# A change to a kernel

A Trainium2 kernel in raw Bass. Each change is traced through the code before it is run; then its result is given, and at the end why.

## The inputs

From the reference program:

~~~python
D_MODEL = 1024
BATCH = 1
SEQ = 512
DEPTH = 1
CHUNK = 64
Q_BLOCK = 128
HEAD_DIM = 64
N_DIFF_HEADS = 4
N_SB_HEADS = 8
DIFF_WIDTH = N_DIFF_HEADS * 2 * HEAD_DIM
SB_WIDTH = N_SB_HEADS * HEAD_DIM
MIX_WIDTH = DIFF_WIDTH + SB_WIDTH
IN_WIDTH = 3 * MIX_WIDTH
D_FF = 4 * D_MODEL
ROPE_THETA = 10000.0
NORM_EPS = 1e-6
N_MOD = 6
DEPTH_2 = 2
N_MIXERS = 2
EXPAND = 2
D_INNER = EXPAND * D_MODEL
CONV_WIDTH = 31
CONV_IN_PROJ = 3 * D_INNER
RET_HEADS = 4
RET_QK_DIM = D_MODEL // RET_HEADS
RET_V_DIM = D_INNER // RET_HEADS
RET_IN_PROJ = 2 * RET_HEADS * RET_QK_DIM + 2 * D_INNER
CHUNK_2 = 128
ROPE_BASE = 10000.0
EPS = 1e-6
N_CONV_LAYERS = (DEPTH_2 + 1) // 2
N_RET_LAYERS = DEPTH_2 // 2
_first_inputs = second_inputs
_narrow_inputs = second_inputs
M_HEADS = 8
M_DQK = 64
M_DV = 128
M_QK = M_HEADS * M_DQK
M_V = M_HEADS * M_DV
M_CONV = 4
S_HEADDIM = 64
S_INNER = D_MODEL
S_HEADS = S_INNER // S_HEADDIM
S_GROUPS = 4
S_STATE = 128
S_CONV = 4
D_FF_3 = 2752
FFN_CONV = 3
def setup_inputs(seed=0):
    out = dict(first_inputs(seed))
    for name, value in second_inputs(seed + 1).items():
        if name != "x":
            out[name + "_2"] = value
    for name, value in third_inputs(seed + 2).items():
        if name != "x":
            out[name + "_3"] = value
    return out
def setup_inputs(seed=0):
    import zlib
    import numpy as np
    out = dict(_drawn_inputs(seed))
    spreads = {}
    factors = {'mix_norm_g': 3.235, 'lambda_q1': 5.858, 'lambda_k2': 8.0, 'diff_subln_g': 4.43}
    for name, (base, spread) in spreads.items():
        noise = np.random.default_rng([zlib.crc32(name.encode()), seed]).standard_normal(out[name].shape)
        drawn = base * np.exp(spread * noise) if base else spread * noise
        out[name] = __import__('jax').numpy.asarray(drawn.astype(out[name].dtype))
    for name, factor in factors.items():
        out[name] = (out[name] * factor).astype(out[name].dtype)
    return out
~~~

## The kernel

This version passes the check below. Parts that the changes do not touch are left out, as marked.

~~~python
import math
from contextlib import ExitStack, contextmanager
import concourse.bass as bass
import numpy as np
from concourse import mybir
F32 = mybir.dt.float32
F32R = mybir.dt.float32r
I32 = mybir.dt.int32
ALU = mybir.AluOpType
ACT = mybir.ActivationFunctionType
AX_X = mybir.AxisListType.X
ds = bass.ds
P = 128
S = 512
# ... lines 15 to 17 left out
TW = 256
# ... lines 19 to 23 left out
CONV_K = 31
# ... lines 25 to 82 left out
def col(st, name, c, rows=P):
# ... lines 84 to 86 left out
def sems(nc, ctx, prefix, names):
    taken = {s.num for s in FINISHED}
    made = []
    for n in names.split():
        s = ctx.enter_context(nc.semaphore(f"{prefix}_{n}"))
        while s.num in taken:
            s = ctx.enter_context(nc.semaphore(f"{prefix}_{n}_instead_of_{s.num}"))
        made.append(s)
    CURRENT.extend(made)
    SEMS_OF.setdefault(id(ctx), []).extend(made)
    return made
class Part:
    def __init__(self, ctx):
        self.ctx, self.programs, self.inner = ctx, {}, []
# ... lines 101 to 110 left out
def meeting(nc, name):
    ctx = ExitStack()
    met, = sems(nc, ctx, name, "met")
# ... lines 114 to 142 left out
        before = meeting(nc, f"{name}{n}")
# ... lines 144 to 165 left out
def load_parts(nc, st, t):
    ctx = ExitStack()
    (cleared, const_in, rows_in, x_in, turned, params_out, xt_turned, x_out,
     lam_done, c_in, c_act, squares_in, first_rows_in) = sems(
# ... lines 170 to 174 left out
    moves, r, st.col0 = [], 0, {}
# ... lines 176 to 178 left out
        st.col0[name] = r
# ... lines 180 to 222 left out
    def _(act):
# ... lines 224 to 233 left out
        for c in range(KC):
            act.wait_ge(xt_turned, c + 1)
            act.activation(st.X[:, c, :], st.PS[:, c % 4, :], ACT.Copy).then_inc(x_out, 1)
# ... lines 237 to 263 left out
    def _(pe):
# ... lines 265 to 273 left out
        pe.transpose(st.PS[:, 7, 0:P], rows[:, 0, :], st.ident).then_inc(turned, 1)
    @part.vector
    def _(dve):
        for e, c in st.eps.items():
            ins = dve.memset(c, e)
        ins.then_inc(params_out, 1)
# ... lines 280 to 287 left out
    def _(act):
        act.wait_ge(turned, 2)
        act.activation(st.params[:, P:5 * P], st.PS[:, 4, :], ACT.Copy)
        act.activation(st.params[:, 5 * P:n_rows], st.PS[:, 5, 0:tail_rows], ACT.Copy).then_inc(params_out, 1)
# ... lines 292 to 308 left out
def modulation_parts(nc, st, t, c_act, first_turned, norm_sum):
    ctx = ExitStack()
# ... lines 311 to 313 left out
    landed = sems(nc, ctx, "ada", " ".join(f"landed{s}" for s in range(N)))
    free = sems(nc, ctx, "ada", " ".join(f"free{s}" for s in range(N)))
    asked, added, by_pe, later_added, later_summed = sems(
# ... lines 317 to 321 left out
    sums = st.A[:, 24:24 + len(by_dve), :].rearrange("p c (h n) -> p (c h) n", h=2)
# ... lines 323 to 434 left out
def norm_part(nc, st, name, src, width, eps, gain, shift=None, out=None, split=None, centre=False,
              silu=False, times=None, tmp=None, scratch=None, src_ready=None, banks=(4, 5), banks_free=None):
    ctx = ExitStack()
    n = len(src)
    squared, added, rstd_in, scaled = sems(nc, ctx, name, "squared added rstd scaled")
    total, centred = sems(nc, ctx, name, "total centred") if centre else [None, None]
    silued, timed = sems(nc, ctx, name, "silued timed") if silu else [None] * 2
    hi_in, lo_in = sems(nc, ctx, name, "hi lo") if split else [None, None]
# ... lines 443 to 465 left out
    def _(act):
# ... lines 467 to 479 left out
        def hi(c):
            if times:
                act.wait_ge(timed, c + 1)
            if shift and not silu and not out:
                act.activation(split[0][c], y[c], ACT.Identity, bias=shift[c]).then_inc(hi_in, 1)
            else:
                act.activation(split[0][c], y[c], ACT.Copy).then_inc(hi_in, 1)
        LAG = 3 if silu else 0
        for c in range(n + LAG):
            if c < n and (silu or split or shift_after):
                act.wait_ge(scaled, c + 1)
                if silu:
                    act.activation(y[c], y[c], ACT.Silu, bias=shift[c]).then_inc(silued, 1)
# ... lines 493 to 523 left out
def first_norm_parts(nc, st, src, eps, gain, shift, hi, lo, tmp, scratch, eps_in):
    ctx = ExitStack()
    squared, added, rstd_in, scaled, hi_in, lo_in = sems(nc, ctx, "n1", "squared added rstd scaled hi lo")
    sums, apply = Part(ctx), Part(ExitStack())
# ... lines 528 to 544 left out
    def _(act):
        for c in range(KC):
            act.wait_ge(scaled, c + 1)
            act.activation(hi[c], tmp[c], ACT.Identity, bias=shift[c]).then_inc(hi_in, 1)
# ... lines 549 to 562 left out
class EarlyNorm:
    def __init__(self, nc, st, name, src_seg, eps, gain, split, shift=None, inner=None, scratch=19):
        self.nc, self.st, self.src, self.eps, self.gain, self.split = nc, st, src_seg, eps, gain, split
        self.shift, self.inner = shift, inner
        self.ctx = ExitStack()
        (self.raw_hi, self.raw_lo, self.squared, self.added, self.total, self.rstd_in, self.made, self.hi_in,
         self.lo_in) = sems(
# ... lines 570 to 572 left out
        if inner:
            self.mixed, self.gained, self.rescaled = sems(nc, self.ctx, name, "mixed gained rescaled")
# ... lines 575 to 582 left out
        self.sums = [st.PS[:, 6 + k, :] for k in range(n)]
        self.rstd = st.PS[:, 6, :]
        self.scales = [1.0] if not inner else [None, 1.0]
        src_seg.after = self.after_tile
# ... lines 587 to 597 left out
    def scalar(self, act):
        st, X = self.st, self.st.X
        def squares(c):
# ... lines 601 to 605 left out
            for k, out in enumerate(self.halves_of_squares(c)):
                ins = act.activation(out, X[:, c, :], ACT.Square,
                                     scale=self.inner[0][c] if self.inner and k == 0 else D ** -0.5)
            ins.then_inc(self.squared, 1)
        def raw(c):
            act.activation(self.RH[c], X[:, c, :], ACT.Copy, scale=self.gain[c]).then_inc(self.raw_hi, 1)
# ... lines 612 to 631 left out
        for c in range(8):
            act.wait_ge(self.made, c + 1)
            y = st.PS[:, 4 + c % 2, :]
            if self.shift:
                act.activation(self.split[0][c], y, ACT.Identity, bias=self.shift[c]).then_inc(self.hi_in, 1)
            else:
                act.activation(self.split[0][c], y, ACT.Copy).then_inc(self.hi_in, 1)
        for c in range(8 * bool(self.inner)):
            act.activation(X[:, c, :], X[:, c, :], ACT.Copy, scale=self.inner[3][c]).then_inc(self.gained, 1)
# ... lines 641 to 644 left out
    def after_tile(self, dve, i, p):
        for c in (4 * i + 2 * p, 4 * i + 2 * p + 1):
# ... lines 647 to 649 left out
            if c:
                dve.wait_ge(self.squared, c + 1)
                dve.drain()
                for a, q in zip(self.acc, self.halves_of_squares(c)):
                    ins = dve.tensor_tensor(a, q, a, ALU.add)
                ins.then_inc(self.added, 1)
    def vector(self, dve):
        st, X = self.st, self.st.X
# ... lines 658 to 660 left out
        if self.inner:
# ... lines 662 to 664 left out
            dve.tensor_scalar(self.acc[1], self.sums[1], e, None, ALU.add).then_inc(self.mixed, 1)
# ... lines 666 to 699 left out
        st = self.st
# ... lines 701 to 715 left out
class CentredNorm:
    def __init__(self, nc, st, name, src_seg, eps, gain, bias, split=None, pre=None, scratch=None):
        self.st, self.src, self.gain, self.bias, self.split, self.pre = st, src_seg, gain, bias, split, pre
        self.eps = eps * pre[1] if pre else eps
        self.ctx = ExitStack()
        self.added, self.total, self.centred, self.squared, self.summed, self.rstd_in, self.scaled, self.hi_in, \
            self.lo_in = sems(nc, self.ctx, name, "added total centred squared summed rstd scaled hi lo")
        if pre:
            self.gained, = sems(nc, self.ctx, name, "gained")
            self.weight = eps ** 0.5
        scratch = st.spare if scratch is None else scratch
        spare = lambda k: scratch[:, k, :]
        self.acc, self.mean, self.rstd = spare(0), spare(1), spare(2)
        self.sq = [spare(3 + k) for k in range(4)]
        self.own = [spare(7), spare(9), spare(8), spare(9), spare(8), spare(9), spare(10), spare(11)]
        self.TOTAL, self.SUMSQ = st.PS[:, 4, :], st.PS[:, 5, :]
        src_seg.after = self.after_tile
# ... lines 733 to 738 left out
    def after_tile(self, dve, i, p):
        X = self.st.X
# ... lines 741 to 749 left out
    def tensor(self, pe):
# ... lines 751 to 757 left out
        if self.pre:
            for n, k in enumerate((0, 6, 7)):
                pe.matmul(self.SUMSQ, ones, self.own[k], start=(n == 0), stop=False)
        for c in range(KC):
            pe.wait_ge(self.squared, c + 1)
            pe.matmul(self.SUMSQ, ones, self.sq[c % 4], start=(c == 0 and not self.pre),
                      stop=(c == KC - 1)).then_inc(self.summed, 1)
    def scalar(self, act):
        st, X = self.st, self.st.X
# ... lines 767 to 769 left out
        for c in range(KC if self.pre else 0):
# ... lines 771 to 775 left out
            act.activation(X[:, c, :], X[:, c, :], ACT.Copy, scale=self.pre[0][c]).then_inc(self.gained, 1)
        for c in range(KC):
            act.wait_ge(self.centred, c + 1)
            if c >= 4:
                act.wait_ge(self.summed, c - 3)
            act.activation(self.sq[c % 4], X[:, c, :], ACT.Square).then_inc(self.squared, 1)
        act.wait_ge(self.summed, KC)
        act.activation(self.sq[0], self.SUMSQ, ACT.Ln, bias=st.eps_col(self.eps), scale=1.0 / D)
        act.drain()
        act.activation(self.rstd, self.sq[0], ACT.Exp, scale=-0.5).then_inc(self.rstd_in, 1)
        if not self.split:
            for c in range(KC):
                act.wait_ge(self.scaled, c + 1)
                act.activation(X[:, c, :], X[:, c, :], ACT.Identity, bias=self.bias[c]).then_inc(self.hi_in, 1)
            return
        for c in range(KC):
            act.wait_ge(self.scaled, c + 1)
            act.activation(self.split[0][c], X[:, c, :], ACT.Identity, bias=self.bias[c]).then_inc(self.hi_in, 1)
        for c in range(KC):
            act.wait_ge(self.lo_in, c + 1)
            act.activation(X[:, c, :], X[:, c, :], ACT.Identity, bias=self.bias[c])
    def vector(self, dve):
        X = self.st.X
# ... lines 799 to 805 left out
        def low(c):
            dve.wait_ge(self.hi_in, c + 1)
            dve.scalar_tensor_tensor(self.split[1][c], X[:, c, :], self.bias[c], self.split[0][c].bitcast(F32),
# ... lines 809 to 819 left out
def split_part(nc, st, name, src, hi, lo):
    ctx = ExitStack()
    made, hi_in, lo_in = sems(nc, ctx, name, "made hi lo")
# ... lines 823 to 825 left out
    def _(act):
        act.wait_ge(made, 1)
        for c in range(len(src)):
            act.activation(hi[c], src[c], ACT.Copy).then_inc(hi_in, 1)
# ... lines 830 to 833 left out
            dve.wait_ge(hi_in, c + 1)
            dve.tensor_tensor(lo[c], src[c], hi[c].bitcast(F32), ALU.subtract).then_inc(lo_in, 1)
    return part
class Phase:
    def __init__(self, col0, act=None, dve=None, order=None, takes=None, more=None, act_more=None, halves=None):
        self.col0, self.act, self.dve, self.more, self.act_more = col0, act, dve, more, act_more
        self.halves = halves
        self.order = order or ("act+dve" if act and dve else "act" if act else "dve")
        self.takes = takes
        self.stages = self.order in ("act+dve", "dve+act", "gate")
class Seg:
    def __init__(self, w, rhs, rounds, phases, stride=2 * TW, mode="features", row0=0, rows=D, width=TW, ready=None, pieces=None):
# ... lines 846 to 852 stand in the diff
                ph.takes = p
    def loads(self):
        return len(self.pieces) if self.pieces else 1 + (self.rows % P > 0)
    def posted_at(self, i, p):
        at = [q for q, ph in enumerate(self.phases) if ph.dve]
        return i * len(at) + (self.post0 + at.index(p) + 1)
    def staged_at(self, i, p):
        at = [q for q, ph in enumerate(self.phases) if ph.stages]
        return i * len(at) + (self.stage0 + at.index(p) + 1)
    def made_at(self, i, p):
        at = [q for q, ph in enumerate(self.phases) if ph.halves]
        return i * len(at) + (self.made0 + at.index(p) + 1)
    def result_ready(self, chunk):
        if self.made_by is not None:
            return self.posted, self.posted_at(chunk // 2, self.made_by)
        return self.posted, self.posted_at(chunk // 4, chunk // 2 % 2)
# ... lines 869 to 872 left out
    def all_ready(self, _):
        return self.posted, self.posted_at(self.rounds - 1, max(q for q, ph in enumerate(self.phases) if ph.dve))
# ... lines 875 to 881 left out
def seg_tiles(eng, seg, peel=False):
    q = len(seg.phases)
    if seg.after:
        for j in range(seg.rounds * q):
            yield seg.base + j, (seg.base + j) // 2, (seg.base + j) % 2, j // q, j % q
        return
    peel = peel or seg.early is not None
    if seg.rounds > 1:
        assert q % 2 == 0
        for p in range(q * peel):
            yield seg.base + p, (seg.base + p) // 2, (seg.base + p) % 2, 0, p
        with eng.Fori(int(peel), seg.rounds) as i:
            for p in range(q):
                yield i * q + (seg.base + p), i * (q // 2) + (seg.base + p) // 2, (seg.base + p) % 2, i, p
    else:
        for p in range(q):
            t = seg.base + p
            yield t, t // 2, t % 2, 0, p
def weights_sems(nc, name):
    ctx = ExitStack()
    return ctx, sems(nc, ctx, name, "landed0 landed1 acc_free0 acc_free1 split_done multiplied staged posted "
                                    "taken asked made rounded")
def weights_part(st, ctx, weight_sems, steps):
    landed, freed = weight_sems[0:2], weight_sems[2:4]
    split_done, multiplied, staged, posted, taken, asked, made, rounded = weight_sems[4:]
    base = stage0 = post = made0 = 0
    landings = [0, 0]
    for g in steps:
        if isinstance(g, Part):
            continue
        g.base, g.stage0, g.post0, g.posted, g.staged = base, stage0, post, posted, staged
# ... lines 913 to 927 left out
        before = sum((g.base + q) % 2 == slot for q in range(p))
# ... lines 929 to 939 left out
    def among_products(pe, g, j, ks):
# ... lines 941 to 949 left out
        for k in ks:
            for b, m in blocks:
                for n, (w, x) in enumerate(((wh, hi), (wh, lo), (wl, hi))):
# ... lines 953 to 956 left out
    def among_take(act, g, j):
# ... lines 958 to 961 left out
        ins = ph.act(act, acc_of(0), i, p)
        ins.then_inc(staged if ph.stages else freed[slot], 1)
        if ph.stages:
            act.drain().then_inc(freed[slot], 1)
    for g in steps:
        if not isinstance(g, Part) and g.among:
            g.products = lambda pe, j, ks, g=g: among_products(pe, g, j, ks)
# ... lines 969 to 972 left out
    def _(sp):
        def seg(g):
            full, rem = divmod(g.rows, P)
            body = g.w[g.row0:g.row0 + full * P, :].rearrange("(k p) n -> p k n", p=P)
            for t, turn, slot, i, p in seg_tiles(sp, g):
# ... lines 978 to 989 left out
                if g.beside_load:
                    g.beside_load(sp, i, p)
        run(steps, "sync", sp, seg)
    @part.vector
    def _(dve):
        def seg(g):
            if not any(ph.dve for ph in g.phases):
                if g.early:
                    dve.wait_ge(multiplied, g.base + SLOTS + 1)
                    g.early.take(dve, acc_of(g.base % 2))
                return
            for t, turn, slot, i, p in seg_tiles(dve, g):
                ph = g.phases[p]
                early = g.early is not None and isinstance(t, int) and t == g.base
                acc = acc_of(slot)
                if early:
                    dve.wait_ge(multiplied, t + SLOTS + 1)
                    acc = g.early.take(dve, acc)
# ... lines 1008 to 1012 left out
                ins = ph.dve(dve, acc, i, p)
                if ph.halves:
                    ins.then_inc(made, 1)
                    hi, lo = (h[:, ds(i * 4 + 2 * p, 2), :] for h in ph.halves)
                    dve.wait_ge(rounded, g.made_at(i, p))
                    ins = dve.tensor_tensor(lo, st.stage[:, p, :, :], hi.bitcast(F32), ALU.subtract)
                ins.then_inc(posted, 1)
# ... lines 1020 to 1022 left out
                if g.after:
                    g.after(dve, i, p)
        run(steps, "vector", dve, seg)
    @part.gpsimd
    def _(pool):
        pool.nop().then_inc(split_done, SLOTS)
        def seg(g):
            full, rem = divmod(g.rows, P)
            parts = [(P, slice(0, full))] + ([(rem, slice(full, full + 1))] if rem else [])
            for t, turn, slot, i, p in seg_tiles(pool, g, peel=g.beside is not None):
# ... lines 1033 to 1039 left out
                for rows, k0, k1 in [(P, k, min(k + 2, full)) for k in range(0, full, 2)] + \
                        ([(rem, full, full + 1)] if rem else []):
                    k = slice(k0, k1)
                    ins = pool.tensor_tensor(st.Wl[0:rows, slot, k, 0:g.width],
                                             st.raw_slot(slot)[0:rows, k, 0:g.width],
                                             st.Wh[0:rows, slot, k, 0:g.width].bitcast(F32), ALU.subtract)
                ins.then_inc(split_done, 1)
                if g.beside:
                    g.beside(pool, i, p)
            if g.beside:
                g.beside(pool, g.rounds, 0)
        run(steps, "gpsimd", pool, seg)
    @part.tensor
    def _(pe):
        pe.nop().then_inc(multiplied, SLOTS)
        def seg(g):
            parts = kparts(g)
            for t, turn, slot, i, p in seg_tiles(pe, g):
                pe.wait_ge(split_done, t + SLOTS + 1)
                pe.wait_ge(freed[slot], turn + 1)
                acc = acc_of(slot)
                early = g.early if g.early is not None and isinstance(t, int) and t == g.base else None
                hi, lo = g.rhs
                wh, wl = st.Wh[:, slot], st.Wl[:, slot]
                if early:
                    early.tensor_shift(pe, wh, wl)
                blocks = [(b, min(P, g.width - b * P)) for b in range(2) if g.width > b * P] \
                    if g.mode != "tokens" else [(b, TW) for b in range(NB)]
                if g.mode == "tokens":
                    order = [(k, rows, b, m) for b, m in blocks for k, rows in parts]
# ... lines 1070 to 1075 stand in the diff
                        pe.wait_ge(early.raw_lo, k + 1)
                    elif g.ready and b == 0:
                        pe.wait_ge(*g.ready(k))
                    for n, (w, x) in enumerate(((wh, hi), (wh, lo), (wl, hi))):
                        if g.mode == "tokens":
                            out = acc[:, b // 2, (b % 2) * TW:(b % 2) * TW + TW]
                            lhs, rhs = x[0:rows, k, b * P:(b + 1) * P], w[0:rows, k, 0:TW]
                        else:
                            out = acc[0:m, b, :]
                            lhs, rhs = w[0:rows, k, b * P:b * P + m], x[0:rows, k, :]
                            if early:
                                rhs = (early.RH if x is hi else early.RL)[k]
                        mm = pe.matmul(out, lhs, rhs, start=(k == parts[0][0] and n == 0),
                                       stop=(k == parts[-1][0] and n == 2))
                mm.then_inc(multiplied, 1)
        run(steps, "tensor", pe, seg)
    @part.scalar
    def _(act):
        for s in range(SLOTS):
            act.nop().then_inc(freed[s], 1)
        def round_stage(g, ph, i, p):
            act.wait_ge(made, g.made_at(i, p))
            act.activation(ph.halves[0][:, ds(i * 4 + 2 * p, 2), :], st.stage[:, p, :, :],
                           ACT.Copy).then_inc(rounded, 1)
        def seg(g):
            if not any(ph.act or ph.halves for ph in g.phases):
                return
            for t, turn, slot, i, p in seg_tiles(act, g):
# ... lines 1104 to 1110 left out
                if ph.order == "dve+act":
                    act.wait_ge(posted, g.posted_at(i, p))
# ... lines 1113 to 1115 left out
                if g.early is not None and isinstance(t, int) and t == g.base:
                    act.wait_ge(g.early.made, g.early.first_made)
                    acc = g.early.first
                ins = ph.act(act, acc, i, p)
                ins.then_inc(staged if ph.stages else freed[slot], 1)
# ... lines 1121 to 1126 left out
        run(steps, "scalar", act, seg)
    return part
def to_chunks(st, c0, func=ACT.Copy, scale=1.0, step=4):
# ... lines 1130 to 1132 left out
def to_tokens(view):
    def act(e, acc, i, p):
        return e.activation(view[:, :, ds(i * (2 * TW) + p * TW, TW)],
                            acc.rearrange("p b (h n) -> p (b h) n", h=2), ACT.Copy)
# ... lines 1137 to 1145 left out
def add_to_x(st, gate=None, x_scale=1.0):
    def dve(e, acc, i, p):
        for b in range(2):
            x = st.X[:, ds(i * 4 + (2 * p + b), 1), :]
            a = acc[:, b:b + 1, :]
            if gate is not None:
                ins = e.scalar_tensor_tensor(x, a, gate[:, ds(i * 4 + (2 * p + b), 1)], x, ALU.mult, ALU.add)
            else:
                ins = e.scalar_tensor_tensor(x, x, x_scale, a, ALU.mult, ALU.add)
        return ins
# ... lines 1156 to 1158 left out
def rope_parts(nc, st, t, tables_free, groups=((0, 4, 1), (5, 2, 6), (3, 7))):
    ctx = ExitStack()
    tables_in, rotated, by_sin, done = sems(nc, ctx, "rope", "tables_in rotated by_sin done")
    cos, sin = st.spare[:, 0, :], st.spare[:, 1, :]
# ... lines 1163 to 1165 left out
    SINED = lambda c: st.spare[:, 2 + ORDER.index(c) % 3, :]
    tables = Part(ctx)
    @tables.sync
    def _(sp):
        sp.wait_ge(*tables_free)
        sp.dma_start(st.spare[:, 0:2, :], t["rope"]).then_inc(tables_in, 16)
# ... lines 1172 to 1193 left out
def attention_part(nc, st, rope_done, hi, lo):
    ctx = ExitStack()
    (scored, maxed, exped, weighted, turned, wt_copied, summed, squared, ss_in, rstd_in, head_out) = sems(
        nc, ctx, "diff", "scored maxed exped weighted turned wt_copied summed squared ss rstd head_out")
    z_in, logged, sp_in, joined, suffixed, a_in, pv_done, pair_out, opened, hi_in, lo_in = sems(
        nc, ctx, "stick", "z logged softplus joined suffixed a pv pair_out opened hi lo")
    later_of, first_of = (lambda h: 2 * h + 1), (lambda h: 2 * h + 2)
    DH, SH, scale = DIFF_W // P, 8, 64 ** -0.5
# ... lines 1202 to 1204 left out
    SQ, LN, RSTD = st.A[:, 30, :], st.spare[:, 0, :], st.A[:, 31, :]
# ... lines 1206 to 1224 left out
    def _(pe):
# ... lines 1226 to 1245 left out
        def weigh(n):
# ... lines 1247 to 1253 left out
            if qb == NB - 1:
                mm.then_inc(summed, 1)
# ... lines 1256 to 1332 left out
    def _(act):
# ... lines 1334 to 1359 left out
        def copy_pair(c):
            act.wait_ge(pv_done, 2 * c + 2)
            act.activation(st.A[:, 12 + c, :], S_OUT, ACT.Copy).then_inc(pair_out, 1)
# ... lines 1363 to 1371 left out
        def copy_wt(n):
            act.wait_ge(turned, n + 1)
            w = (n % NB + 1) * P
            act.activation(WT(n)[:, 0:w], TURNED[:, 0:w], ACT.Copy).then_inc(wt_copied, 1)
        def head_square(h):
            act.wait_ge(summed, h + 1)
# ... lines 1378 to 1387 left out
        def high(c):
            if c < DH:
                act.wait_ge(head_out, c + 1)
            act.activation(hi[c], RESULT[c], ACT.Copy).then_inc(hi_in, 1)
# ... lines 1392 to 1496 left out
def rotary_parts(nc, st, t, memory_free, chunk_ready):
    ctx = ExitStack()
    pos_in, angled, sine = sems(nc, ctx, "rotary", "pos angled sine")
    R = lambda n: st.spare[:, n, :]
# ... lines 1501 to 1504 left out
    def _(sp):
        sp.wait_ge(*memory_free)
        sp.dma_start(posi, t["positions_2"].to_broadcast([P, S])).then_inc(pos_in, 16)
# ... lines 1508 to 1511 left out
        act.activation(half_sin, ang, ACT.Sin, scale=0.5).then_inc(sine, 1)
# ... lines 1513 to 1546 left out
def retention_part(nc, st, t):
    ctx = ExitStack()
    decay_in, scored, decayed, pv_done, copied, squared, added, ss_in, rstd_in, normed = sems(
        nc, ctx, "ret", "decay scored decayed pv copied squared added ss rstd normed")
    Dm = lambda h: st.spare[:, h, :]
    W = lambda h, b: st.spare[:, 4 + 4 * (h % 2) + b, :]
    SUM = lambda h: st.spare[:, 12 + h % 2, :]
    SQ = lambda h, e: st.spare[:, 14 + (3 * h + e) % 2, :] if e else SUM(h)
    O = lambda h, e: st.A[:, (2 * h, 2 * h + 1, 8 + 2 * h, 9 + 2 * h)[e], :]
    part, release = Part(ctx), Part(ExitStack())
    @part.sync
    def _(sp):
        sp.dma_start(st.spare[:, 0:4, :], t["decay"]).then_inc(decay_in, 16)
# ... lines 1560 to 1593 left out
    def _(act):
# ... lines 1595 to 1600 left out
        for h in range(RET_HEADS):
            if h >= 2:
                act.wait_ge(normed, 4 * (h - 1))
            for e in range(4):
# ... lines 1605 to 1608 left out
                act.activation(O(h, e), st.PS[:, 2 + e, :], ACT.Copy).then_inc(copied, 1)
# ... lines 1610 to 1613 left out
    def _(dve):
        dve.wait_ge(decay_in, 16)
        def decay(h, b):
# ... lines 1617 to 1620 left out
            dve.tensor_tensor(W(h, b)[:, 0:S - b * P], st.PS[:, n % 2, 0:S - b * P],
                              Dm(h)[:, 0:S - b * P], ALU.mult).then_inc(decayed, 1)
# ... lines 1623 to 1658 left out
def gates_parts(nc, st, rows_ready):
    ctx = ExitStack()
    biased, logged, scanned, turned, m_ready, floor_in = sems(nc, ctx, "gates", "biased logged scanned turned m floor")
# ... lines 1662 to 1695 left out
    def _(act):
# ... lines 1697 to 1700 left out
        act.activation(t1, t1, ACT.Exp, scale=-1.0)
        act.drain()
        act.activation(t1, t1, ACT.Ln, bias=1.0).then_inc(logged, 1)
        act.wait_ge(m_ready, 1)
        act.activation(floor, t2, ACT.Exp, scale=-1.0).then_inc(floor_in, 1)
# ... lines 1706 to 1715 left out
def mlstm_part(nc, st, beside, rows_beside):
    ctx = ExitStack()
    (scored, spread, exped, weighted, pv_done, kept, squared, measured, rstd_in, scaled, turned, head_out) = sems(
        nc, ctx, "ml", "scored spread exped weighted pv kept squared measured rstd scaled turned head_out")
    V = heads_with_one(st)
    W = lambda h, b: st.spare[:, 4 + 8 * (h % 2) + b, :]
    O = lambda h: st.A[:, 17 + h, :]
    negM = st.Bh[:, 0:2, :]
    SQ = lambda h, q: st.A[:, 25 + 2 * (h % 2), q * P:(q + 1) * P]
    table = lambda k: st.A[:, 26, 32 * k:32 * k + 32]
    SS, T, LN, R, FLOOR = (table(k) for k in range(5))
# ... lines 1727 to 1794 left out
    def _(act):
        def squares(h):
# ... lines 1797 to 1799 left out
            for q in range(NB):
                ins = act.activation(SQ(h, q), O(h)[:, q * P:(q + 1) * P], ACT.Square,
                                     accum_out=SS[:, NB * h + q:NB * h + q + 1])
            ins.then_inc(squared, 1)
# ... lines 1804 to 1813 left out
        for h in range(M_HEADS):
            for b in range(NB):
# ... lines 1816 to 1818 left out
                act.activation(W(h, b)[:, at(b)], SPREAD(h)[:, at(b)], ACT.Exp,
                               bias=st.cols[:, 16 * b + h:16 * b + h + 1]).then_inc(exped, 1)
# ... lines 1821 to 1838 left out
    def _(dve):
# ... lines 1840 to 1853 left out
        def scale(h):
            dve.wait_ge(rstd_in, h // GROUP + 1)
            for q in range(NB):
                o = O(h)[:, q * P:(q + 1) * P]
                ins = dve.tensor_scalar(o, o, R[:, NB * h + q:NB * h + q + 1], None, ALU.mult)
            ins.then_inc(scaled, 1)
# ... lines 1860 to 1892 left out
def steps_parts(nc, st, rows_ready):
    ctx = ExitStack()
    biased, logged, rate_in, dt_in, summed, ended, decayed, turned, free, cols_in = sems(
# ... lines 1896 to 1902 left out
    def _(dve):
# ... lines 1904 to 1919 left out
        dve.drain().then_inc(summed, 1)
        for b in range(NB):
            ins = dve.tensor_scalar(left[:, b * P:(b + 1) * P], total[:, b * P:(b + 1) * P],
                                    total[:, b * P + P - 1:b * P + P], -1.0, ALU.subtract, ALU.mult)
        ins.then_inc(ended, 1)
# ... lines 1925 to 1935 left out
    def _(act):
# ... lines 1937 to 1942 left out
        act.activation(t1, t1, ACT.Exp, scale=-1.0)
        act.drain()
        act.activation(t1, t1, ACT.Ln, bias=1.0).then_inc(logged, 1)
        act.wait_ge(summed, 1)
# ... lines 1947 to 1951 left out
    def _(pe):
        pe.wait_ge(dt_in, 1)
        pe.wait_ge(summed, 1)
# ... lines 1955 to 1961 left out
def mamba_inputs_part(nc, st, name, first, x_ready, banks_free):
    ctx = ExitStack()
    turned, scaled = sems(nc, ctx, name, "turned scaled")
# ... lines 1965 to 1985 left out
def mamba_parts(nc, st, b_ready, x_done):
    ctx = ExitStack()
    (bt_in, bt_kept, end_in, dec_in, cb_in, kept, xd_in, s_in, state_in, spread, exped, weighted, pv_done, crossed,
     joined, turned, out_in) = sems(
# ... lines 1990 to 1995 left out
    W = lambda h: (st.spare[:, 4, :], st.spare[:, 5, :], st.spare[:, 15, :], st.extra[:, 0, :])[h % 4]
# ... lines 1997 to 1999 left out
    R = S_HEADS // S_GROUPS
# ... lines 2001 to 2030 left out
    def _(act):
        for b in range(NC):
            act.wait_ge(bt_in, b + 1)
            act.activation(BT[b], st.PS[:, 4 + b, :], ACT.Copy).then_inc(bt_kept, 1)
        act.wait_ge(end_in, 1)
        act.activation(st.spare[:, 9, 192:256], st.PS[:, 7, 0:64], ACT.Copy).then_inc(dec_in, 1)
# ... lines 2037 to 2113 left out
    def _(act):
        act.wait_ge(s_in, 1)
        act.activation(STATE[0], S_NEW, ACT.Copy).then_inc(state_in, 1)
        for h in range(S_HEADS):
# ... lines 2118 to 2120 left out
            for q in range(NB):
                ins = act.activation(W(h)[:, q * P:(q + 1) * P], st.PS[:, h % 2, q * P:(q + 1) * P], ACT.Exp,
                                     bias=st.cols[:, 16 * q + h:16 * q + h + 1])
            ins.then_inc(exped, 1)
# ... lines 2125 to 2179 left out
def group_norm_parts(nc, st, src, gain, hi, lo, src_ready):
    ctx = ExitStack()
    squared, ss_in, rstd_in, scaled, hi_in, done = sems(nc, ctx, "gn", "squared ss rstd scaled hi done")
    SQ = lambda c: st.spare[:, 8 + c, :]
# ... lines 2184 to 2197 left out
    def _(act):
        act.preload_act_table_set(EXP_AND_LOG)
        for g in range(S_GROUPS):
            act.wait_ge(ss_in, g + 1)
            act.activation(SQ(2 * g), st.PS[:, 4 + g, :], ACT.Ln, bias=st.eps_col(1e-6), scale=1.0 / (2 * P))
            act.drain()
            act.activation(SQ(2 * g), SQ(2 * g), ACT.Exp, scale=-0.5).then_inc(rstd_in, 1)
        for c in range(8):
            act.wait_ge(scaled, c + 1)
            act.activation(hi[c], src[c], ACT.Copy).then_inc(hi_in, 1)
# ... lines 2208 to 2219 left out
def store_part(nc, st, out, chunk_done):
    ctx = ExitStack()
    turned, half_copied, vector_copied, scalar_copied, stored = sems(
# ... lines 2223 to 2227 left out
    def _(pe):
        for c in range(KC):
            pe.wait_ge(*chunk_done(c))
            for b in range(NB):
                mm = pe.transpose(st.PS[:, 2 * b + c // 4, (c % 4) * P:(c % 4 + 1) * P],
                                  st.X[:, c, b * P:(b + 1) * P], st.ident)
# ... lines 2234 to 2243 left out
    def _(act):
        act.wait_ge(turned, 8)
        for b in range(2):
            act.activation(Y[:, b, half(1)], st.PS[:, 2 * b + 1, :], ACT.Copy).then_inc(scalar_copied, 1)
# ... lines 2248 to 2258 left out
def short_conv(st, e, out, acc, taps, weight, rows):
    for back in range(taps):
        for b, m in enumerate(rows):
            w = weight(taps - 1 - back, b, m)
            if back == 0:
                ins = e.tensor_scalar(out[0:m, b, :], acc[0:m, b, :], w, None, ALU.mult)
            else:
                ins = e.scalar_tensor_tensor(out[0:m, b, back:S], acc[0:m, b, 0:S - back], w,
                                             out[0:m, b, back:S], ALU.mult, ALU.add)
        if back < taps - 1:
            e.drain()
    return ins
def param(st, name, c, m=P):
    return st.params[0:m, ds(c + st.col0[name], 1)]
def conv_tiles(st, w, rhs, n, col0, dst, name, bias, taps, first=0):
    def dve(e, acc, i, p):
        return short_conv(st, e, st.A[:, ds(i * 4 + (dst + 2 * p), 2), :], acc, taps,
                          lambda k, b, m: param(st, f"{name}{k}", i * 4 + (2 * p + b + first)), (P, P))
    def act(e, acc, i, p):
        for b in range(2):
            x = st.A[:, ds(i * 4 + (dst + 2 * p + b), 1), :]
            ins = e.activation(x, x, ACT.Silu, bias=param(st, bias, i * 4 + (2 * p + b + first)))
        return ins
# ... lines 2282 to 2289 stand in the diff
    sums = st.PS[:, 4:8, :]
    halfway = st.spare[:, 5:7, :]
    wts = st.spare[:, 9, 0:2 * CONV_K].rearrange("p (k b) -> p k b", b=2)
# ... lines 2293 to 2298 stand in the diff
        for b in range(2):
            e.memset(U[:, b, 0:pad], 0.0)
    def sigmoid(e, acc, i, p):
        e.wait_ge(gate_free, i * 2 + (p // 3 + 1))
        e.sem_inc(going, 1)
        return e.activation(gate, acc, ACT.Sigmoid)
    def silu(e, acc, i, p):
# ... lines 2306 to 2319 stand in the diff
            ins.then_inc(products, 1)
    def glu(e, acc, i, p):
        e.tensor_copy(wts, weights[:, :, ds(i * 4 + 2 * (p // 3), 2)])
        e.tensor_tensor(U[:, 0, pad:pad + S], acc[:, 0, :], gate[:, 0, :], ALU.mult)
        e.drain().then_inc(half_in, 1)
        e.tensor_tensor(U[:, 1, pad:pad + S], acc[:, 1, :], gate[:, 1, :], ALU.mult)
        return e.drain()
    def add_products(e, i, p):
        first = isinstance(i, int) and i == 0 and p < 3
        if first and p == 2:
            rescale(e)
        if first or p % 3 == 2 or isinstance(i, int) and i == 4:
            return
        add_half(e, i * 2 + (p // 3 - 1), p % 3)
    def add_half(e, pair, half):
        e.wait_ge(products, pair * BESIDE + (half + 1) * (BESIDE // 2))
        if half == 0:
            e.sem_inc(going, 1)
        for k in range(1, BESIDE // 2) if half == 0 else range(BESIDE // 2, BESIDE):
            ins = e.tensor_tensor(pool_sum, pool_sum, PROD[k], ALU.add)
            if k == 1:
                ins.then_inc(gate_free, 1)
            e.drain()
        if half == 1:
# ... lines 2344 to 2362 stand in the diff
                   Phase(h * TW, dve=glu, takes=3 * h, more=conv, act_more=act_products),
                   Phase(2 * D_INNER + h * TW, act=silu)]
    seg = Seg(w, rhs, 4, phases, stride=2 * TW)
    seg.beside = add_products
    seg.first_sums = lambda e: add_half(e, 7, 0)
    seg.last_sums = lambda e: add_half(e, 7, 1)
# ... lines 2369 to 2374 stand in the diff
def conv_norm_parts(nc, st, name, src, eps, gain, shift, times, split, conv_in):
    ctx = ExitStack()
    (pivot_in, early_summed, rest_read, rest_summed, centred_p, centred_v, squared, added, var_in, rstd_in, scaled,
     silued, timed, hi_in, lo_in) = sems(
        nc, ctx, name, "pivot_in early_summed rest_read rest_summed centred_p centred_v squared added var_in "
                       "rstd scaled silued timed hi lo")
    n, width = len(src), D_INNER
    EARLY, BY_POOL, HALF, RING = 10, 10, 8, 5
    LATE = (14, 15)
    by_vector = [*LATE, *range(BY_POOL, LATE[0])]
    order = [*range(BY_POOL), *by_vector]
    TOTAL, SUMSQ, REST = st.PS[:, 0, :], st.PS[:, 1, :], st.PS[:, 2, :]
    pivot, logs = st.spare[:, 7, :], st.spare[:, 12, :]
    pivot_v, offset, rstd, square_mean = (st.PS[:, k, :] for k in range(3, 7))
    rest, rest_sq = st.spare[:, 14, :], st.spare[:, 13, :]
    ring = [st.spare[:, 3, :], st.spare[:, 4, :], st.spare[:, 8, :], st.extra[:, 0, :], st.extra[:, 1, :]]
# ... lines 2391 to 2394 left out
    def _(pe):
# ... lines 2396 to 2410 left out
        for m, c in enumerate(LATE):
# ... lines 2412 to 2421 left out
    def _(act):
        act.drain()
        act.wait_ge(early_summed, 1)
        act.activation(pivot, TOTAL, ACT.Copy, scale=1.0 / (EARLY * P)).then_inc(pivot_in, 1)
        act.activation(pivot_v, TOTAL, ACT.Copy, scale=1.0 / (EARLY * P)).then_inc(pivot_in, 1)
        for k, c in enumerate(order):
# ... lines 2428 to 2436 left out
        act.activation(logs, square_mean, ACT.Ln, bias=st.eps_col(eps))
        act.drain()
        act.activation(rstd, logs, ACT.Exp, scale=-0.5).then_inc(rstd_in, 1)
        def silu(c):
            act.wait_ge(scaled, c + 1)
            act.activation(src[c], src[c], ACT.Silu, bias=shift[c]).then_inc(silued, 1)
        def hi(c):
            act.wait_ge(timed, c + 1)
            act.activation(split[0][c], src[c], ACT.Copy).then_inc(hi_in, 1)
# ... lines 2446 to 2466 left out
    def _(dve):
        dve.drain()
        dve.wait_ge(pivot_in, 2)
        for n_late, c in enumerate(by_vector):
# ... lines 2471 to 2514 left out
    part.second_half, part.beside = second_half, behind_first_tile
    return part
def gated_ffn_steps(nc, st, t, H, B, first_ready):
# ... lines 2518 to 2520 left out
    def pair(g, j0, rounds, width, ready):
# ... lines 2522 to 2528 left out
        def gate_silu(e, acc, i, p):
            for b, m in enumerate(rows):
                x = gate[0:m, ds(i * 2 + (j0 + b), 1), :]
                ins = e.activation(x, x, ACT.Silu, bias=param(st, "fgb", chunk(i, b), m))
            return ins
        def product(e, acc, i, p):
# ... lines 2535 to 2545 left out
            for b, m in enumerate(rows):
                ins = e.tensor_tensor(at(B[1], b, m), at(val, b, m), at(B[0], b, m).bitcast(F32), ALU.subtract)
            return ins
        c0 = g * D + j0 * P
        seg = Seg(wu, H, rounds, [Phase(c0, act=gate_silu, dve=gate_conv, order="dve+act"),
                                  Phase(FFN3 + c0, dve=product, takes=0)], stride=TW, width=width, ready=ready)
        seg.made_by = 1
# ... lines 2553 to 2566 left out
def program(nc, t, out):
    ctx = ExitStack()
    st = Store()
# ... lines 2570 to 2573 left out
    with ctx:
        base = -(-nc.sbuf_base // 32) * 32
        st.Bh, st.Bl = sb("Bh", [P, KC, S], F32R), sb("Bl", [P, KC, S], F32R)
        st.spare = nc.alloc_sbuf_tensor_at("spare", [P, 2 * KC, S], F32, offset=base)
        assert nc.sbuf_base >= base + 2 * KC * S * 4
        st.X = sb("X", [P, KC, S])
        early = -(-nc.sbuf_base // 32) * 32
        st.A = sb("A", [P, 32, S])
        st.early = nc.alloc_sbuf_tensor_at("early", [P, 2 * KC, S], F32R, offset=early)
        assert nc.sbuf_base == early + 32 * S * 4
        st.raw = sb("raw", [P, 8, S])
        st.Wh, st.Wl = sb("Wh", [P, SLOTS, KC, TW], F32R), sb("Wl", [P, SLOTS, KC, TW], F32R)
        st.Hh, st.Hl = sb("Hh", [P, KC, S], F32R), sb("Hl", [P, KC, S], F32R)
        st.params = sb("params", [P, 8 * P])
        st.squares = sb("squares", [P, len(CONST_SQ), P])
        st.round_sq = sb("round_sq", [P, 3, P], F32R)
        st.ident_r, st.causal_neg_r, st.strict_neg_r = (st.round_sq[:, k, :] for k in range(3))
        st.small = sb("small", [P, 16])
        st.cols = sb("cols", [P, 128])
        mod = sb("mod", [P, 64])
        st.heads = sb("heads", [16, 8])
        st.skip = sb("skip", [P, 8])
        st.inv_freq = sb("inv_freq", [P, 1])
        misc = sb("misc", [P, 8])
        st.extra = sb("extra", [P, 2, S])
        st.vec = sb("vec", [P, KC, 2], F32R)
        st.vec_sum = sb("vec_sum", [P, 8])
        st.gain_3_4 = sb("gain_3_4", [P, 2 * KC])
        st.PS = ctx.enter_context(nc.psum_tensor("PS", [P, 8, S], F32))
        st.mod, st.gain = mod[:, 0:48], mod[:, 48:64]
        st.neg_lam, st.subln = misc[:, 0:1], misc[:, 1:2]
        st.eps = {1e-6: misc[:, 2:3], 1e-5: misc[:, 3:4], 1e-5 * 1e-6: misc[:, 4:5]}
        st.eps_col = lambda e: st.eps[e]
        st.sq = {n: st.squares[:, k, :] for k, n in enumerate(CONST_SQ)}
        st.ident, st.ones = st.sq["ident"], st.sq["ones"]
        st.raw_slot = lambda s: st.raw[:, 4 * s:4 * s + 4, :].rearrange("p c (h n) -> p (c h) n", h=2)
        st.stage = st.A[:, 28:32, :].rearrange("p (s b) n -> p s b n", s=2)
        A = lambda a, n: chunks(st.A, a, n)
        X = chunks(st.X, 0, KC)
        H, B = (st.Hh, st.Hl), (st.Bh, st.Bl)
        halves = lambda pair: (chunks(pair[0], 0, KC), chunks(pair[1], 0, KC))
        both = (chunks(st.Hh, 0, 8) + chunks(st.Bh, 0, 8), chunks(st.Hl, 0, 8) + chunks(st.Bl, 0, 8))
# ... lines 2616 to 2619 left out
        def first_steps():
# ... lines 2621 to 2634 left out
            beside = ((), (0, 1, 2, 3), (), (), (4,), (5, 6), (7,), (8, 9), (10,), (11, 12), (13,), (14, 15))
# ... lines 2636 to 2743 left out
        def fourth_steps():
# ... lines 2745 to 2752 left out
            waiting = [st.spare[:, 8:10, :], st.spare[:, 10:12, :], st.spare[:, 2:4, :], st.A[:, 29:31, :]]
            def wait_for_sigmoid(e, acc, i, p):
                return e.activation(waiting[2 * i + p], acc, ACT.Copy)
            def other_gate():
                part = Part(ExitStack())
                @part.scalar
                def _(act):
                    for j, x in enumerate(waiting):
# ... lines 2761 to 2824 left out
~~~

## The check

Each version is built for the chip and then run in the instruction-level simulator with its race detector on. The run must end, and the outputs must be finite and agree with the reference within bounds. A version can fail by a data race, a semaphore race, a deadlock, NaN or inf, wrong values, a read of memory that it has not written, or a refusal by the build. The simulator fills memory that was never written with NaN and refuses most reads of bytes that still belong to an earlier tile. The race detector takes semaphore waits and drains, with what follows from them, as order. Queue order serves between TensorE's matmuls and transposes, except in the row-tile case below; on another engine it does not order a compute instruction's write after an earlier compute instruction's read, whatever the distance. It also counts as data races, when nothing orders them, two engines on one PSUM bank and 32-partition quadrant, reads included; two matmuls from different row tiles of one tiling mode into one bank and quadrant; and two Pool instructions in which different Q7 cores both read or both write the same 16 partitions, the cores being counted from each operand's start partition. A wait on an engine's compute instruction covers its earlier compute instructions. Most reads of SBUF or PSUM bytes last written under another tensor's name are refused, padding included.

## Change 1, to the kernel above

~~~diff
--- before.py
+++ after.py
@@ -846,7 +846,7 @@
         self.w, self.rhs, self.rounds, self.phases, self.mode = w, rhs, rounds, phases, mode
         self.row0, self.rows, self.stride, self.width, self.ready = row0, rows, stride, width, ready
         self.k_order, self.pieces = None, pieces
-        self.made_by = self.beside = self.beside_load = self.after = self.early = None
+        self.made_by = self.beside = self.beside_load = self.after = self.early = self.within = None
         self.among = False
         for p, ph in enumerate(phases):
             if ph.order == "act+dve" and ph.takes is None:
@@ -1070,6 +1070,8 @@
                 else:
                     order = [(k, rows, b, m) for k, rows in parts for b, m in blocks]
                 for k, rows, b, m in order:
+                    if g.within and k == 2 and b == 0:
+                        g.within(pe, i, p)
                     if early and b == 0:
                         if k == 3:
                             early.tensor_sums(pe)
@@ -2282,8 +2284,8 @@
     return tiles(w, rhs, n, col0, act=act, dve=dve, order="dve+act")
 def conv_module_steps(nc, st, w, rhs, rescale):
     ctx = ExitStack()
-    products, half_in, begun, gate_free, pool_done, going, summed = sems(
-        nc, ctx, "dw", "products half_in begun gate_free pool_done going summed")
+    products, half_in, begun, diagonals, tapped, gate_free, pool_done, going, summed = sems(
+        nc, ctx, "dw", "products half_in begun diagonals tapped gate_free pool_done going summed")
     pad = CONV_K - 1
     U = st.spare[:, 0:3, :].rearrange("p c n -> p (c n)")[:, 0:2 * (S + 32)].rearrange("p (b n) -> p b n", b=2)
     gate = st.spare[:, 3:5, :]
@@ -2293,6 +2295,8 @@
     pool_sum = st.spare[:, 10:12, :]
     PROD = (pool_sum, gate, st.spare[:, 12:14, :], st.spare[:, 14:16, :], st.extra[:, :, :], st.A[:, 14:16, :])
     BESIDE = len(PROD)
+    BY_TENSOR = (BESIDE, BESIDE + 2)
+    diagonal = [st.spare[:, 8, h * 2 * P:(h + 1) * 2 * P] for h in range(2)]
     dw0 = st.col0["dw0"]
     weights = st.params[:, dw0:dw0 + 16 * CONV_K].rearrange("p (k c) -> p k c", c=16)
     def clear(e):
@@ -2306,14 +2310,16 @@
         return e.activation(st.A[:, ds(i * 4 + (16 + 2 * (p // 3)), 2), :], acc, ACT.Silu)
     def act_products(e, i, p):
         e.wait_ge(half_in, i * 2 + (p // 3 + 1))
-        for n in range(2):
-            for b in range(2):
-                if n == 0 and b == 1:
-                    e.wait_ge(seg.posted, seg.posted_at(i, p))
-                k = BESIDE + n
-                e.activation(sums[:, 2 * (k % 2) + b, :], U[:, b, k:k + S], ACT.Identity,
-                             bias=param(st, "conv_dw_b_2", i * 4 + (2 * (p // 3) + b)) if n == 0 else 0.0,
-                             scale=wts[:, k, b:b + 1]).then_inc(begun, 1)
+        for n, k in enumerate(BY_TENSOR):
+            ins = e.activation(diagonal[p // 3][:, n * P:(n + 1) * P], st.ident, ACT.Copy, scale=wts[:, k, 0:1])
+        ins.then_inc(diagonals, 1)
+        bias = lambda b: param(st, "conv_dw_b_2", i * 4 + (2 * (p // 3) + b))
+        for k, b in ((BESIDE + 1, 0), (BESIDE + 1, 1), (BESIDE, 1)):
+            if (k, b) == (BESIDE + 1, 1):
+                e.wait_ge(seg.posted, seg.posted_at(i, p))
+            e.activation(sums[:, 2 * (k % 2) + b, :], U[:, b, k:k + S], ACT.Identity,
+                         bias=bias(b) if k == BESIDE or b == 0 else 0.0,
+                         scale=wts[:, k, b:b + 1]).then_inc(begun, 1)
         for k in range(BESIDE):
             for b in range(2):
                 ins = e.activation(PROD[k][:, b, :], U[:, b, k:k + S], ACT.Copy, scale=wts[:, k, b:b + 1])
@@ -2344,19 +2350,39 @@
             e.drain().then_inc(pool_done, 1)
     def conv(e, i, p):
         h = p // 3
-        for k in range(BESIDE + 2, CONV_K):
-            for b in range(2):
-                if k < BESIDE + 4:
-                    e.wait_ge(begun, i * 8 + (4 * h + 2 * (k - BESIDE - 2) + b + 1))
-                s = sums[:, 2 * (k % 2) + b, :]
+        def tap(k, n, both=(0, 1)):
+            for b in both:
+                s = sums[:, 2 * n + b, :]
                 e.scalar_tensor_tensor(s, U[:, b, k:k + S], wts[:, k, b:b + 1], s, ALU.mult, ALU.add)
-            if k % 2:
+        taps = range(BESIDE + 3, CONV_K)
+        ALONE = 4
+        e.wait_ge(begun, i * 6 + (3 * h + 2))
+        for k in taps[:ALONE]:
+            tap(k, 1)
+            e.drain()
+        e.wait_ge(begun, i * 6 + (3 * h + 3))
+        tap(BESIDE + 2, 0, (1,))
+        tap(taps[ALONE], 1)
+        e.drain()
+        e.wait_ge(tapped, i * 2 + (h + 1))
+        for n, k in enumerate(taps[ALONE + 1:]):
+            tap(k, n % 2)
+            if n % 2:
                 e.drain()
         e.drain()
         e.wait_ge(pool_done, i * 2 + (h + 1))
         e.tensor_tensor(halfway, sums[:, 0:2, :], pool_sum, ALU.add)
         e.drain()
         e.tensor_tensor(st.A[:, ds(i * 4 + 2 * h, 2), :], halfway, sums[:, 2:4, :], ALU.add).then_inc(summed, 2)
+    def taps_of_first(pe, i, p):
+        if p % 3 != 2:
+            return
+        h = p // 3
+        pe.wait_ge(diagonals, i * 2 + (h + 1))
+        for n, k in enumerate(BY_TENSOR):
+            mm = pe.matmul(sums[:, 0, :], diagonal[h][:, n * P:(n + 1) * P], U[:, 0, k:k + S],
+                           start=(n == 0), stop=(n == 1))
+        mm.then_inc(tapped, 1)
     phases = []
     for h in range(2):
         phases += [Phase(D_INNER + h * TW, act=sigmoid, order="gate"),
@@ -2369,6 +2395,7 @@
     clearing = Part(ctx)
     clearing.vector(clear)
     clearing.gpsimd(lambda e: e.nop().then_inc(gate_free, 1))
+    seg.within = taps_of_first
     seg.chunk_ready = lambda c: (summed, c + 1)
     seg.all_posted = lambda: (seg.posted, seg.posted_at(3, 4))
     return clearing, seg
~~~

### Trace

1. The diff, hunk by hunk.
   - `Seg` gains `within = None`.
   - The PE loop calls `g.within(pe, i, p)` at `k == 2 and b == 0`.
   - The "dw" group gains the semaphores `diagonals` and `tapped`.
   - `BY_TENSOR = (6, 8)` is added, with `diagonal[h]`, 256 columns each, in `spare[:, 8]`.
   - `act_products` makes the diagonals, then starts three sums where it started four.
   - `conv` on DVE is reordered, with `begun` counted by 6 per round and a wait on `tapped`.
   - `taps_of_first` on PE writes `sums[:, 0]`, which is PSUM bank 4.
   - `seg.within` is set.

2. Is every tap added once? `BESIDE` is 6, so Pool sums taps 0–5 for both b.
   - For b=0, PE takes 6 and 8, and ACT takes 7.
   - For b=1, ACT takes 7 and 6, and DVE takes 8 through `tap(BESIDE + 2, 0, (1,))`.
   - `taps = range(9, 31)` is 22 taps. 9–12 go to n=1, then 13 to n=1, then `taps[5:]` = 14..30 alternate between n=0 and n=1.

   All 31 appear once for each b. For b=0 the bias is added at (7,0). For b=1 it is added at (6,1), since `k == BESIDE`, and (7,1) gets 0.0. Each b gets it once.

3. Matmul operands. `diagonal` is `ident` scaled per partition, so it is symmetric and `lhsT.T @ U` gives w[p]·U[p, n]. Tap 6 has `start` and tap 8 has `stop`. The output is 512 fp32, exactly one bank. Both operands are fp32 SBUF on 128 partitions, as in `pe.matmul(self.SUMSQ, ones, self.sq[c % 4], ...)`. The tile's own open group is in `acc`. The body of `acc_of` is left out, but `sums` held banks 4–7 across the same tiles, and the Trainium skill limits the effect of a group's start flag to its own bank and quadrants.

4. Are the columns PE reads written? `U[:, 0, 6:518]` and `U[:, 0, 8:520]` cover pad columns below 30, zeroed by `clear`, and data columns from 30 on, which `glu` writes up to 541. `e.drain().then_inc(half_in, 1)` follows the b=0 half. ACT waits on `half_in` before the diagonals, and PE waits on `diagonals`, so PE inherits that order. The second diagonal write carries the increment and covers the first. Each pair writes all 256 columns of its diagonal under the name `spare` before the read.

5. `begun` counts. Each pair adds 3, in the order (7,0), (7,1), (6,1).
   - i=0,h=0: DVE waits 2, then touches banks 6 and 7; it waits 3, then bank 5.
   - i=0,h=1: 5 and 6.
   - i=2,h=0: 14 and 15.
   - i=3,h=1: 23 and 24, and the total is 24.

   A threshold of 2 means both (7,b) are finished. Only ACT increments it, in order.

6. Does ACT read U[:, 1] too early? (7,1) and then (6,1) follow `e.wait_ge(seg.posted, ...)`, and `glu` returns a drain that carries `posted`. That line closes it.

7. Bank sharing. While PE may be in bank 4, ACT writes 6, 7 and 5, and DVE works on 6, 7 and 5 only. DVE enters bank 4 at `taps[ALONE + 1:]`, after `e.wait_ge(tapped, i * 2 + (h + 1))`. Could PE overwrite bank 4 while DVE still reads the previous pair? The last such read is `halfway = sums[:, 0:2] + pool_sum`, before the next `glu`. The drain there carries `half_in`, then `diagonals`, then PE. Ordered. An earlier ACT or DVE user of bank 4, before pair 0, lies behind the same chain.

8. DVE's own dependences. Taps 9–12 each end in a drain. Taps 8 and 13 touch disjoint banks (5, and 6–7), then drain. Tap 14 goes to banks 4–5 and 15 to 6–7, then drain, and so on. n=16 (tap 30) is followed by the drain before `pool_done`. No accumulator is reread undrained.

9. Overwrites of inputs. The next `glu` writes U[:, 0] after a conv that waited on `tapped`, so PE's reads are over. `wts` is rewritten after `begun` is full and after `pool_done`, which needs all ACT products. `diagonal[h]` is rewritten two pairs later, with `tapped` passed by DVE and then `half_in` taken by ACT.

10. Does PE's new wait make a cycle? In tile 3h+2 of pair n, PE waits on `diagonals`. That needs ACT in tile 3h+1, then `half_in` from `glu(n)`, then DVE done with conv(n-1). Conv(n-1) needs `tapped` from an earlier PE tile and `pool_done`. Pool gives that after its split of tile 3h+1, from products ACT has already made. `gate_free` for the sigmoid comes from Pool in tile 3h. Nothing in the chain needs PE to finish tile 3h+2. Pair 0 needs `diagonals` >= 1, and the last pair needs 8 with i=3,p=5 inside the PE loop. The dispatch lines of `act_more` (1104–1126) are partly left out, but the silu of 3h+2 is a later tile on ACT.

11. Call count. `within` runs for every p but returns unless `p % 3 == 2`, so for p=2 and p=5, with h 0 and 1. In feature order (k, then b) the test is met once per tile. `tapped` rises by one per pair: 1, 2, ..., 8.

12. Who else holds `spare[:, 8]`? In the module, U is in 0–2, gate 3–4, halfway 5–6, wts 9, pool_sum 10–11 and products 12–15, so 8 is free. Afterwards it is a `ring` entry in `conv_norm_parts`. ACT reaches that part after the silu of tile 5, whose product follows the tap matmuls on PE, and then gives `pivot_in`. Earlier readers on PE finish before `multiplied` lets `glu` run. What `rescale` on Pool touches in pair 0 is left out, so whether it uses this chunk stays unseen.

13. Semaphores: two more names in a group with seven, unpacked in matching order.

14. Weighing: no fault follows from the printed lines. The riskiest new access is PE's write of bank 4 beside DVE's running sums, closed by `e.wait_ge(tapped, ...)` on one side and by `half_in` then `diagonals` on the other. What remains is the unseen use of `spare[:, 8]` by `rescale`. The forecast is that this version passes.

Verdict before the run: it passes the check (chance of passing: 85 in 100).

### Result

The version passed the check. It also gave the right result on a Trainium2 chip.

## Why change 1 passed

A near version failed with a data race:

~~~text
RaceCondition: Single-core race (core 0)
READ(PS) without proper synchronization with prior op WRITE(PS) which is DVE instruction #600, but this READ is only synchronized with DVE instructions through #599.
Prior Instruction I-13694 : DVE TensorScalarPtr wait:S[dw_begun]>=3 out=[dt.float32@PS_set+2560:[[4096, 128], [1, 512]]] in=[dt.float32@spare_49_set+552:[[8192, 128], [1, 512]], dt.float32@spare_49_set+4625:[[8192, 128], [1, 1]], dt.float32@PS_set+2560:[[4096, 128], [1, 512]]] op0=AluOpType.mult reverse0=False op1=AluOpType.add reverse1=False apply_transpose=False is_tensor_scalar_addr=False is_scalar_tensor_tensor=True is_tensor_tensor_scan=False negate_second_output=False 
[cut]
~~~

From that version to this one:

~~~diff
--- before.py
+++ after.py
@@ -2363,7 +2363,9 @@
         e.wait_ge(begun, i * 6 + (3 * h + 3))
         tap(BESIDE + 2, 0, (1,))
+        tap(taps[ALONE], 1)
+        e.drain()
         e.wait_ge(tapped, i * 2 + (h + 1))
-        for n, k in enumerate(taps[ALONE:]):
-            tap(k, 1 - n % 2)
+        for n, k in enumerate(taps[ALONE + 1:]):
+            tap(k, n % 2)
             if n % 2:
                 e.drain()
~~~

`conv` splits a pair's taps over several writers, so each running sum has DVE read-modify-writes whose order needs a drain. The tightest spot is bank 5. `tap(BESIDE + 2, 0, (1,))` updates it with tap 8, and the main loop's first `tap(k, n % 2)`, tap 14, reads it again. Between them stand `tap(taps[ALONE], 1)`, which is tap 13 on banks 6 and 7, and the `e.drain()` after it.

The near version lacked that drain. Its loop ran tap 13 at n=0 and tap 14 at n=1, and drained only after tap 14. The message fits: the prior write is at `PS_set+2560`, and 2560/512 is bank 5. Its input `spare_49_set+552` is 544+8, so U for b=1 at tap 8. Its weight, 4625, is 4608+17, that is `wts[:, 8, 1:2]`. The wait `dw_begun>=3` puts it in the first pair. The reader is cut off, but is likely tap 14 for b=1.

The deciding rule comes from the message and the stated check: a later DVE read of what DVE wrote needs a drain or wait. The wait on `tapped` follows PE, whose chain goes back to `half_in`, before tap 8, so it does not cover that write. The Trainium skill's Vector engine page also says its pipeline flush does not make a same-engine read-after-write safe.

The trace in hindsight. Step 8 decided it: it paired taps 8 and 13 on disjoint banks (5, and 6 and 7), then the drain, then tap 14 on banks 4 and 5, which is exactly the place of the near version's race. Step 14 called bank 4 between PE and DVE the riskiest access. Step 7 closed that side with the `tapped` and `diagonals` counts, which recount correctly. Steps 3, 10 and 12 touched left-out lines (`acc_of`, part of the `act_more` dispatch, and what `rescale` uses). The pass shows that none of them breaks this version in the simulator, and the chip run gave the right result.

To carry over. When taps of a running sum move to another engine or into a different order, list for each PSUM bank the consecutive DVE read-modify-writes and find a drain between each two. A wait on another engine's semaphore serves only if its chain starts after the earlier write.
